# A change to a kernel

A Trainium2 kernel in raw Bass for eight cores. Each change is traced through the code before it is run; then its result is given, and at the end why.

## The reference

~~~python
import math
import jax, jax.numpy as jnp
from jax import lax
import numpy as np
D_MODEL = 1024
BATCH = 16
SEQ = 2048
DEPTH = 4
CHUNK = 64
D_MIX = D_MODEL
LRU_HEADS = 8
LRU_WIDTH = D_MIX // 2
LRU_HEAD_DIM = LRU_WIDTH // LRU_HEADS
SC_GROUPS = 8
SC_WIDTH = D_MIX - LRU_WIDTH
SC_GROUP_DIM = SC_WIDTH // SC_GROUPS
LRU_CONV = 4
SC_CONV = 3
MLP_CONV = 3
D_FF = 3 * D_MODEL
LRU_C = 8.0
IN_COLS = 2 * LRU_WIDTH + 3 * SC_WIDTH
EPS = 1e-6
kernel_name = "hybrid_rglru_shortconv_convffn_trunk"
def rms_norm(x, g):
    xf = x.astype(jnp.float32)
    y = xf * lax.rsqrt(jnp.mean(xf * xf, axis=-1, keepdims=True) + EPS)
    return (y * g.astype(jnp.float32)).astype(x.dtype)
def causal_dwconv(x, w, b=None):
    k_width = w.shape[0]
    s = x.shape[1]
    xp = jnp.pad(x, ((0, 0), (k_width - 1, 0), (0, 0)))
    y = xp[:, 0:s] * w[0]
    for k in range(1, k_width):
        y = y + xp[:, k:k + s] * w[k]
    if b is not None:
        y = y + b
    return y
def block_diag_linear(x, w, b):
    bsz, s, _ = x.shape
    h, dh, _ = w.shape
    xh = x.reshape(bsz, s, h, dh)
    y = jnp.einsum('bshd,hde->bshe', xh, w) + b
    return y.reshape(bsz, s, h * dh)
def linear_scan(a, b):
    def combine(left, right):
        a_l, b_l = left
        a_r, b_r = right
        return a_l * a_r, a_r * b_l + b_r
    _, h = lax.associative_scan(combine, (a, b), axis=1)
    return h
def rg_lru(x, w_a, b_a, w_x, b_x, lam):
    xf = x.astype(jnp.float32)
    r = jax.nn.sigmoid(block_diag_linear(xf, w_a.astype(jnp.float32), b_a.astype(jnp.float32)))
    i = jax.nn.sigmoid(block_diag_linear(xf, w_x.astype(jnp.float32), b_x.astype(jnp.float32)))
    log_a = -LRU_C * r * jax.nn.softplus(-lam.astype(jnp.float32))
    a = jnp.exp(log_a)
    mult = jnp.sqrt(jnp.clip(-jnp.expm1(2.0 * log_a), 0.0, None))
    h = linear_scan(a, mult * (i * xf))
    return h.astype(x.dtype)
def setup_inputs(seed: int = 0) -> dict:
    key = jax.random.key(seed)
    ks = jax.random.split(key, 24)
    f32 = jnp.float32
    def nrm(k, shape, fan_in):
        return jax.random.normal(k, shape, f32) * (fan_in ** -0.5)
    def gain(k, shape):
        return 1.0 + 0.05 * jax.random.normal(k, shape, f32)
    def bias(k, shape):
        return 0.01 * jax.random.normal(k, shape, f32)
    u = jax.random.uniform(ks[7], (DEPTH, LRU_WIDTH), f32, 0.9, 0.999)
    s = u ** (1.0 / LRU_C)
    lam = jnp.log(s) - jnp.log1p(-s)
    return {
        "x": jax.random.normal(ks[0], (BATCH, SEQ, D_MODEL), f32),
        "norm1_g": gain(ks[1], (DEPTH, D_MODEL)),
        "w_in": nrm(ks[2], (DEPTH, D_MODEL, IN_COLS), D_MODEL),
        "lru_conv_w": nrm(ks[3], (DEPTH, LRU_CONV, LRU_WIDTH), LRU_CONV),
        "lru_conv_b": bias(ks[4], (DEPTH, LRU_WIDTH)),
        "lru_w_a": nrm(ks[5], (DEPTH, LRU_HEADS, LRU_HEAD_DIM, LRU_HEAD_DIM), LRU_HEAD_DIM),
        "lru_b_a": bias(ks[6], (DEPTH, LRU_HEADS, LRU_HEAD_DIM)),
        "lru_w_x": nrm(ks[8], (DEPTH, LRU_HEADS, LRU_HEAD_DIM, LRU_HEAD_DIM), LRU_HEAD_DIM),
        "lru_b_x": bias(ks[9], (DEPTH, LRU_HEADS, LRU_HEAD_DIM)),
        "lru_lambda": lam,
        "sc_conv_w": nrm(ks[10], (DEPTH, SC_CONV, SC_WIDTH), SC_CONV),
        "lru_out_g": gain(ks[11], (DEPTH, LRU_WIDTH)),
        "sc_out_g": gain(ks[12], (DEPTH, SC_WIDTH)),
        "w_out": nrm(ks[13], (DEPTH, D_MIX, D_MODEL), D_MIX),
        "norm2_g": gain(ks[14], (DEPTH, D_MODEL)),
        "mlp_w_up": nrm(ks[15], (DEPTH, D_MODEL, D_FF), D_MODEL),
        "mlp_w_gate": nrm(ks[16], (DEPTH, D_MODEL, D_FF), D_MODEL),
        "mlp_conv_w": nrm(ks[17], (DEPTH, MLP_CONV, D_FF), MLP_CONV),
        "mlp_conv_b": bias(ks[18], (DEPTH, D_FF)),
        "mlp_w_down": nrm(ks[19], (DEPTH, D_FF, D_MODEL), D_FF),
        "final_g": gain(ks[20], (D_MODEL,)),
    }
def reference(x, norm1_g, w_in, lru_conv_w, lru_conv_b, lru_w_a, lru_b_a, lru_w_x, lru_b_x,
              lru_lambda, sc_conv_w, lru_out_g, sc_out_g, w_out, norm2_g, mlp_w_up, mlp_w_gate,
              mlp_conv_w, mlp_conv_b, mlp_w_down, final_g):
    h = x
    for l in range(DEPTH):
        u = rms_norm(h, norm1_g[l])
        proj = jnp.einsum('bsd,dc->bsc', u, w_in[l])
        o = 0
        lru_x = proj[..., o:o + LRU_WIDTH]; o += LRU_WIDTH
        lru_gate = proj[..., o:o + LRU_WIDTH]; o += LRU_WIDTH
        sc_b = proj[..., o:o + SC_WIDTH]; o += SC_WIDTH
        sc_c = proj[..., o:o + SC_WIDTH]; o += SC_WIDTH
        sc_v = proj[..., o:o + SC_WIDTH]
        xa = causal_dwconv(lru_x, lru_conv_w[l], lru_conv_b[l])
        ya = rg_lru(xa, lru_w_a[l], lru_b_a[l], lru_w_x[l], lru_b_x[l], lru_lambda[l])
        ya = ya * jax.nn.gelu(lru_gate, approximate=True)
        yb = sc_b * causal_dwconv(sc_c * sc_v, sc_conv_w[l])
        y = jnp.concatenate([rms_norm(ya, lru_out_g[l]), rms_norm(yb, sc_out_g[l])], axis=-1)
        h = h + jnp.einsum('bsc,cd->bsd', y, w_out[l])
        v = rms_norm(h, norm2_g[l])
        up = jnp.einsum('bsd,df->bsf', v, mlp_w_up[l])
        gate = jnp.einsum('bsd,df->bsf', v, mlp_w_gate[l])
        act = jax.nn.gelu(causal_dwconv(up, mlp_conv_w[l], mlp_conv_b[l]), approximate=True) * gate
        h = h + jnp.einsum('bsf,fd->bsd', act, mlp_w_down[l])
    return rms_norm(h, final_g)
~~~

## The kernel

This version passes the check below. Parts that the changes do not touch are left out, as marked.

~~~python
import numpy as np
from contextlib import ExitStack
import concourse.bass as bass
import concourse.mybir as mybir
from concourse.bass_utils import run_bass_kernel_spmd
F32 = mybir.dt.float32
BF16 = mybir.dt.bfloat16
AF = mybir.ActivationFunctionType
ALU = mybir.AluOpType
D = 1024
S = 2048
L = 4
NCORES = 8
SPC = 2
N = 512
NTS = S // N
KC = D // 128
NF = 24
EPS = 1e-6
SLOT = 1024
PIECE = 4 * SLOT
NPA = 7
NPM = 18
P_G1, P_CW, P_CB, P_BA, P_BX, P_LAM, P_SW, P_GA, P_GB, P_G2, P_MW, P_MB, P_FG = (
    0, 8, 24, 28, 32, 36, 40, 52, 56, 60, 68, 140, 164)
P_MD, P_M1, P_LD, P_L1, P_L2, P_SD, P_S1, NPV = 172, 220, 244, 256, 264, 268, 276, 280
SET_G = "gelu_apprx_tanh_and_others"
SET_E = "natural_log_exp_and_others"
class Eng:
    def __init__(self, name, h, sem, is_dma=False):
        self.name, self.h, self.sem, self.is_dma = name, h, sem, is_dma
        self.count = 0
        self.known = {}
        self.snaps = {}
class Buf:
    __slots__ = ("name", "w", "r", "ap")
    def __init__(self, name, ap=None):
        self.name = name
        self.ap = ap
        self.w = None
        self.r = {}
class Sched:
    def _deps(self, reads, writes):
        deps = {}
        def add(e, t):
            if e.is_dma:
                t = e.count
            if t > deps.get(e, 0):
                deps[e] = t
        for b in reads:
            if b.w is not None:
                add(*b.w)
        for b in writes:
            if b.w is not None:
                add(*b.w)
            for e, t in b.r.items():
                add(e, t)
        return deps
    def _wait(self, eng, deps):
        order = sorted(deps.items(), key=lambda it: it[0].is_dma)
        for e, t in order:
            if e is eng and eng.name == "pe":
                continue
            if t > eng.known.get(e, 0):
                eng.h.wait_ge(e.sem, t)
                self._learn(eng, e, t)
    def _learn(self, eng, e, t):
        known = eng.known
        if t > known.get(e, 0):
            known[e] = t
        for x, u in e.snaps.get(t, {}).items():
            if u > known.get(x, 0):
                known[x] = u
    def _mark(self, eng, tk, reads, writes):
        for b in reads:
            if tk > b.r.get(eng, 0):
                b.r[eng] = tk
        for b in writes:
            b.w = (eng, tk)
            b.r = {}
    def op(self, eng, reads, writes, fn):
        self._wait(eng, self._deps(reads, writes))
        ins = fn()
        eng.count += 1
        ins.then_inc(eng.sem, 1)
        eng.snaps[eng.count] = {x: u for x, u in eng.known.items() if x is not eng}
        self._mark(eng, eng.count, reads, writes)
    def dma(self, q, chan, reads, writes, fn):
        self._wait(q, self._deps(reads, writes))
        ins = fn()
        chan.count += 16
        ins.then_inc(chan.sem, 16)
        chan.snaps[chan.count] = {x: u for x, u in q.known.items() if x is not chan}
        self._mark(chan, chan.count, reads, writes)
class Pool:
    def __init__(self, name, bufs):
        self.name, self.bufs = name, bufs
        self.at = [0.0] * len(bufs)
        self.free = [True] * len(bufs)
    def best(self):
        i = None
        for k, f in enumerate(self.free):
            if f and (i is None or self.at[k] < self.at[i]):
                i = k
        return i
class Val:
    __slots__ = ("pool", "slot", "buf", "last_w", "since", "left", "end")
    def __init__(self, pool=None, buf=None):
        self.pool, self.buf = pool, buf
        self.slot = None
        self.last_w = None
        self.since = []
        self.left = 0
        self.end = 0.0
    @property
    def ap(self):
        return self.buf.ap
class Task:
    __slots__ = ("eng", "occ", "lat", "uses", "outs", "fn", "aset", "lane", "seq", "npred", "succ", "ready",
                 "start", "xfer", "tail")
class Graph:
    def __init__(self):
        self.tasks = []
    def add(self, eng, cost, uses, outs, fn, aset=None, lane=0, xfer=0.0, after=(), behind=None):
        t = Task()
        t.eng, (t.occ, t.lat) = eng, cost
        t.uses, t.outs, t.fn, t.aset, t.lane = uses, outs, fn, aset, lane
        t.seq = len(self.tasks)
        t.succ, t.npred, t.ready, t.xfer, t.tail = [], 0, 0.0, xfer, []
        if behind is not None:
            behind.tail.append(t)
            t.npred += 1
        preds = {}
        for v in uses:
            if v.last_w is not None:
                preds[v.last_w.seq] = v.last_w
        for v in outs:
            if v.last_w is not None:
                preds[v.last_w.seq] = v.last_w
            for r in v.since:
                preds[r.seq] = r
        for p in after:
            preds[p.seq] = p
        preds.pop(t.seq, None)
        for p in preds.values():
            p.succ.append(t)
            t.npred += 1
        for v in uses:
            v.since.append(t)
        for v in outs:
            v.last_w = t
            v.since = []
        for v in set(uses) | set(outs):
            v.left += 1
        self.tasks.append(t)
        return t
TABLE = 1.3
HOLD = 6.0
MARGIN = {0: 0.4, 1: 0.25}
def arrange(graph):
    engines = ("pe", "act", "dve", "pool", "sp")
    ready = {e: [] for e in engines}
    free = {e: 0.0 for e in engines}
# ... lines 164 to 170 left out
    def begin(t):
        at = t.ready
        if t.eng == "pe":
            at += MARGIN[t.lane]
        for v in t.outs:
            if v.pool is not None and v.slot is None:
                i = v.pool.best()
                if i is None:
                    return None
                if v.pool.at[i] > at:
                    at = v.pool.at[i]
        return at
# ... lines 183 to 207 left out
    while left:
# ... lines 209 to 247 left out
        for s in t.succ:
# ... lines 249 to 252 left out
            if s.npred == 0:
                ready[s.eng].append(s)
                touched.add(s.eng)
        for s in t.tail:
            if at > s.ready:
                s.ready = at
            s.npred -= 1
            if s.npred == 0:
                ready[s.eng].append(s)
                touched.add(s.eng)
        for x in touched:
            picks[x] = choose(x)
    graph.span = max(free.values())
    graph.busy = busy
    return order
C_MM = 0.2165
A_PS, A_PSB, A_PSS, A_SB, A_SBB, A_TINY = (0.50, 0.68), (0.59, 0.77), (0.68, 0.86), (0.54, 0.72), (0.71, 0.89), (0.18, 0.34)
G_TT = (1.2, 1.4)
FIRST = "dve"
HOW = ("dve", "dve", "dve")
V_TT, V_ST, V_SCAN, V_TINY = (0.61, 0.78), (0.67, 0.84), (1.20, 1.38), (0.11, 0.26)
def build_nc():
    nc = bass.Bass("TRN2", target_bir_lowering=False)
    es = ExitStack()
    def dram(name, shape, dt=F32, kind="ExternalInput"):
        return nc.dram_tensor(name, shape, dt, kind=kind).ap()
    xT = dram("xT", [SPC, D, S])
    pvec = dram("pvec", [128, L, NPV])
    bdw = dram("bdw", [128, L * 1024])
    w_a = dram("w_a", [L, NPA, 128, PIECE])
    w_m = dram("w_m", [L, NPM, 128, PIECE])
    yT = dram("yT", [SPC, D, S], kind="ExternalOutput")
    ca = dram("ca", [L, NPA, 128, PIECE], BF16, "Internal")
    cm = dram("cm", [L, NPM, 128, PIECE], BF16, "Internal")
    def sb(name, shape, dt=F32):
        return es.enter_context(nc.sbuf_tensor(name, shape, dt))
    def sem(name):
        return es.enter_context(nc.semaphore(name))
    eng = {
        "pe": Eng("pe", nc.tensor, sem("s_pe")),
        "act": Eng("act", nc.scalar, sem("s_act")),
        "dve": Eng("dve", nc.vector, sem("s_dve")),
        "pool": Eng("pool", nc.gpsimd, sem("s_pool")),
        "sp": Eng("sp", nc.sync, sem("s_sp")),
    }
    sc = Sched()
    def chan(name):
        return Eng(name, None, sem("c_" + name), is_dma=True)
    NTA, NTM, NRM, NRA = 13, 4, 5, 3
    h_sb = [sb(f"h{s}", [128, KC, N]) for s in range(SPC)]
    v_sb = [sb(f"v{s}", [128, KC, N], BF16) for s in range(SPC)]
    act_sb = sb("actb", [128, NF, N], BF16)
    yy_sb = sb("yy", [128, KC, N], BF16)
# ... lines 306 to 327 left out
    ps_t = [es.enter_context(nc.psum_tensor(f"ps{i}", [128, N], F32)) for i in range(8)]
    def pool(name, tiles):
        return Pool(name, [Buf(f"{name}{i}", t) for i, t in enumerate(tiles)])
# ... lines 331 to 333 left out
    p_rm, p_ra = pool("rm", rm_sb), pool("ra", ra_sb)
    def fixed(name):
        return Val(buf=Buf(name))
    hv = [[fixed(f"h{s}_{k}") for k in range(KC)] for s in range(SPC)]
    vv = [[fixed(f"v{s}_{k}") for k in range(KC)] for s in range(SPC)]
    av = [fixed(f"a{f}") for f in range(NF)]
    yv = [fixed(f"y{k}") for k in range(KC)]
    v_tlu = [[fixed(f"tlu{s}_{f}") for f in range(NF)] for s in range(SPC)]
    v_tll = [[fixed(f"tll{s}_{j}") for j in range(4)] for s in range(SPC)]
    v_tlc = [[fixed(f"tlc{s}_{j}") for j in range(4)] for s in range(SPC)]
    v_cru = [[fixed(f"cru{s}_{l}") for l in range(L)] for s in range(SPC)]
    v_crl = [[fixed(f"crl{s}_{l}") for l in range(L)] for s in range(SPC)]
    v_crc = [[fixed(f"crc{s}_{l}") for l in range(L)] for s in range(SPC)]
    v_sth = [[[fixed(f"sth{s}_{l}_{j}") for j in range(4)] for l in range(L)] for s in range(SPC)]
    v_scr, v_pv, v_der, v_tmp, v_cst, v_ones = (fixed(n) for n in
                                               ("scr", "pv", "der", "tmp", "cst", "ones"))
    v_bd = [fixed(f"bd{l}") for l in range(L)]
    v_ca = [[fixed(f"ca{l}_{p}") for p in range(NPA)] for l in range(L)]
    v_cm = [[fixed(f"cm{l}_{p}") for p in range(NPM)] for l in range(L)]
    c_pv, c_bd = chan("pv"), [chan(f"bd{l}") for l in range(L)]
    c_x = [[chan(f"x{s}_{k}") for k in range(KC)] for s in range(SPC)]
    c_rm, c_sm = [chan(f"rm{i}") for i in range(NRM)], [chan(f"sm{i}") for i in range(NRM)]
    c_rf = [chan(f"rf{i}") for i in range(NRM)]
    c_ru = [chan(f"ru{i}") for i in range(NRA)]
    c_ra, c_sa = [chan(f"ra{i}") for i in range(NRA)], [chan(f"sa{i}") for i in range(NRA)]
    c_out = [chan(f"out{i}") for i in range(NTA)]
    g = Graph()
    def bufs(vals):
        return [v.buf for v in vals]
    def op(e, cost, reads, writes, fn, aset=None, lane=0):
        def go():
            sc.op(eng[e], bufs(reads), bufs(writes), fn)
        return g.add(e, cost, reads, writes, go, aset, lane)
    def mm(n, reads, bank, pairs, lane, start=True, stop=True, after=()):
        def go():
            pe = eng["pe"]
            sc._wait(pe, sc._deps(bufs(reads), [bank.buf]))
            ins = None
            for i, (lhsT, rhs) in enumerate(pairs()):
                ins = nc.tensor.matmul(bank.ap[:, :], lhsT, rhs, start=(start and i == 0),
                                       stop=(stop and i == n - 1))
            pe.count += 1
            ins.then_inc(pe.sem, 1)
            pe.snaps[pe.count] = {x: u for x, u in pe.known.items() if x is not pe}
            sc._mark(pe, pe.count, bufs(reads), [bank.buf])
        occ = n * C_MM
        g.add("pe", (occ, occ + 0.25), reads, [bank], go, None, lane, 0.0, after)
    def dma(q, ch, reads, writes, fn, xfer, lane=0, behind=None):
        def go():
            sc.dma(eng[q], ch(), bufs(reads), bufs(writes), fn)
        return g.add(q, (0.55, 0.6) if q == "pool" else (0.08, 0.1), reads, writes, go, None, lane, xfer, (), behind)
    def pcol(l, c):
        return pv_sb[:, l, c:c + 1]
    def dcol(l, i, j):
        return der_sb[:, l, i, j:j + 1]
    vec, sca, ten = nc.vector, nc.scalar, nc.tensor
    def stt(reads, writes, out, in0, scalar, in1, op0=ALU.mult, op1=ALU.add, lane=0, cost=V_ST):
        op("dve", cost, reads, writes, lambda: vec.scalar_tensor_tensor(
            out=out(), in0=in0(), scalar=scalar, in1=in1(), op0=op0, op1=op1), None, lane)
    def tt(reads, writes, out, in0, in1, alu, lane=0, cost=V_TT):
        return op("dve", cost, reads, writes, lambda: vec.tensor_tensor(out=out(), in0=in0(), in1=in1(), op=alu), None, lane)
    def act(reads, writes, out, in_, func, cost, aset=None, lane=0, bias=None, scale=None):
        kw = {}
        if bias is not None:
            kw["bias"] = bias
        if scale is not None:
            kw["scale"] = scale
        op("act", cost, reads, writes, lambda: sca.activation(out=out(), in_=in_(), func=func, **kw), aset, lane)
    dma("sp", lambda: c_pv, [], [v_pv], lambda: nc.sync.dma_start(out=pv_sb[:, :, :], in_=pvec), 1.0)
    def load_x(s, t, held=()):
        for k in range(KC):
            dma("sp", lambda k=k: c_x[s][k], list(held), [hv[s][k]], lambda k=k: nc.sync.dma_start(
                out=h_sb[s][:, k, :], in_=xT[s, k * 128:(k + 1) * 128, t * N:(t + 1) * N]), 0.9)
# ... lines 407 to 411 left out
    lam = pv_sb[:, :, P_LAM:P_LAM + 4]
    op("act", A_TINY, [v_pv], [v_tmp], lambda: sca.activation(
        out=tmp_sb[:, :, :], in_=lam, func=AF.Exp, scale=-1.0), SET_E)
    op("act", A_TINY, [v_tmp, v_cst], [v_tmp], lambda: sca.activation(
        out=tmp_sb[:, :, :], in_=tmp_sb[:, :, :], func=AF.Ln, bias=cst_sb[:, 1:2], scale=1.0), SET_E)
    for idx, col in ((0, P_BA), (1, P_BX)):
        op("dve", V_TINY, [v_pv], [v_der], lambda idx=idx, col=col: vec.tensor_scalar(
            out=der_sb[:, :, idx, :], in0=pv_sb[:, :, col:col + 4], scalar1=0.5, scalar2=None, op0=ALU.mult))
    for idx, mul in ((2, 4.0), (3, -4.0)):
        op("dve", V_TINY, [v_tmp], [v_der], lambda idx=idx, mul=mul: vec.tensor_scalar(
            out=der_sb[:, :, idx, :], in0=tmp_sb[:, :, :], scalar1=mul, scalar2=None, op0=ALU.mult))
    def halves(ap):
        return ap.rearrange("p (a b) -> p a b", b=2048)
    def load_bd(l, held):
        dma("pool", lambda: c_bd[l], held, [v_bd[l]], lambda: nc.gpsimd.dma_start(
            out=bd_sb[:, l, :, :, :].rearrange("p g j c -> p (g j c)"), in_=bdw[:, l * 1024:(l + 1) * 1024]), 1.8)
    last = {}
    def ring(first, l, count, pl, src, cache, vc, cl, cs, lane, cf):
        out = []
        for p in range(count):
            if first:
                early = lane == 0 and l == 0
                pool_, land, keep = (p_rm, c_rf, c_sm) if early and p >= NRA else (pl, cf, cs)
                v = Val(pool=pool_)
                behind = last.get("first" if l == 0 else pl)
                held = [hv[0][5]] if early and p == 0 else []
                d = dma("pool", lambda v=v, land=land: land[v.slot], held, [v], lambda v=v, p=p: nc.gpsimd.dma_start(
                    out=halves(v.ap[:, :]), in_=halves(src[l, p])), 6.2, lane, behind)
                last[pl] = last["first"] = d
                if lane == 0 and p == 0:
                    load_bd(l, [])
                if early and p == NRA:
                    load_x(1, 0, [v])
                dma("sp", lambda v=v, keep=keep: keep[v.slot], [v], [vc[l][p]], lambda v=v, p=p: nc.sync.dma_start(
                    out=cache[l, p], in_=v.ap[:, :]), 3.2, lane)
            else:
                v = Val(pool=pl)
                behind = last.get(pl)
                last[pl] = dma("sp", lambda v=v: cl[v.slot], [vc[l][p]], [v], lambda v=v, p=p: nc.sync.dma_start(
                    out=v.ap[:, :], in_=cache[l, p]), 3.2, lane, behind)
            out.append(v)
        return out
    def wslot(pieces, i, c):
        v = pieces[i // 4]
        o = (i % 4) * SLOT + c * 128
        return v.ap[:, o:o + 128]
    def stats(srcs, scale, lane=0, how="pool"):
        n = len(srcs)
        e, cost_add = ((nc.gpsimd, G_TT) if how == "pool" else (nc.vector, V_TT))
        acc = Val(pool=p_ac) if how != "pe" else None
        bank = Val(pool=p_ps) if how == "pe" else None
        prev = None
        for i, (sv, ap, cost) in enumerate(srcs):
            q = Val(pool=p_sq)
            act([sv], [q], lambda q=q: q.ap[:, :], lambda ap=ap: ap, AF.Square, cost, None, lane)
            if how == "pe":
                mm(1, [v_ones, q], bank, lambda q=q: [(ones_sb[:, :], q.ap[:, :])], lane, i == 0, i == n - 1)
                continue
            if i == 0:
                prev = q
                continue
            out = acc if i < n - 1 else Val(pool=p_sq)
            op(how, cost_add, [prev, q], [out], lambda a=prev, b=q, o=out: e.tensor_tensor(
                out=o.ap[:, :], in0=a.ap[:, :], in1=b.ap[:, :], op=ALU.add), None, lane)
            prev = out
        if how != "pe":
            bank = Val(pool=p_ps)
            mm(1, [v_ones, prev], bank, lambda: [(ones_sb[:, :], prev.ap[:, :])], lane)
        rs = Val(pool=p_ta)
        act([bank, v_cst], [rs], lambda: rs.ap[:, :], lambda: bank.ap[:, :], AF.Ln, A_PSB, SET_E, lane,
            bias=cst_sb[:, 0:1], scale=scale)
        act([rs], [rs], lambda: rs.ap[:, :], lambda: rs.ap[:, :], AF.Exp, A_SB, SET_E, lane, scale=-0.5)
        return rs
    def norm_h(s, l, gcol, how):
        rs = stats([(hv[s][k], h_sb[s][:, k, :], A_SB) for k in range(KC)], 1.0 / D, how=how)
        for k in range(KC):
            stt([hv[s][k], rs, v_pv], [vv[s][k]], lambda k=k: v_sb[s][:, k, :], lambda k=k: h_sb[s][:, k, :],
                pcol(l, gcol + k), lambda: rs.ap[:, :], ALU.mult, ALU.mult)
    done = []
    def phase_a(s, t, l):
        first = s == 0 and t == 0
        w = ring(first, l, NPA, p_ra, w_a, ca, v_ca, c_ra, c_sa, 0, c_ru)
        norm_h(s, l, P_G1, ("pe" if l == 0 else HOW[0]) if t == 0 else HOW[0])
        def proj(j, blk):
            bank = Val(pool=p_ps)
            i = j * 5 + blk
            mm(KC, [w[i // 4]] + vv[s], bank,
                lambda: [(wslot(w, i, k), v_sb[s][:, k, :]) for k in range(KC)], 0, after=window)
            return bank
        for j in range(4):
            window = done[-2] if len(done) > 1 else ()
            bl = proj(j, 0)
            x = Val(pool=p_ta)
            if t < NTS - 1:
                act([bl], [v_tll[s][j]], lambda j=j: tl_lx[s][:, j, :], lambda bl=bl: bl.ap[:, N - 3:N], AF.Copy, A_TINY)
            act([bl, v_pv], [x], lambda x=x: x.ap[:, :], lambda bl=bl: bl.ap[:, :], AF.Identity, A_PSS,
                bias=pcol(l, P_CB + j), scale=pcol(l, P_CW + j * 4 + 3))
            for k in (2, 1, 0):
# ... lines 510 to 573 left out
        if t < NTS - 1:
            def small(reads, writes, out, in0, in1, alu):
                tt(reads, writes, lambda: out, lambda: in0, lambda: in1, alu, cost=V_TINY)
            tl, cr = tl_lx[s], cr_lx[s][:, l, :, :]
            small(v_tll[s] + [v_pv], [v_crl[s][l]], cr, tl[:, :, :],
                  pv_sb[:, l, P_LD:P_LD + 12].rearrange("p (j c) -> p j c", c=3), ALU.mult)
            s8 = scr[:, 0:8].rearrange("p (j c) -> p j c", c=2)
            small(v_tll[s] + [v_pv], [v_scr], s8, tl[:, :, 1:3],
                  pv_sb[:, l, P_L1:P_L1 + 8].rearrange("p (j c) -> p j c", c=2), ALU.mult)
            small([v_scr], [v_crl[s][l]], cr[:, :, 0:2], cr[:, :, 0:2], s8, ALU.add)
            s4 = scr[:, 8:12].rearrange("p (j c) -> p j c", c=1)
            small(v_tll[s] + [v_pv], [v_scr], s4, tl[:, :, 2:3],
                  pv_sb[:, l, P_L2:P_L2 + 4].rearrange("p (j c) -> p j c", c=1), ALU.mult)
            small([v_scr], [v_crl[s][l]], cr[:, :, 0:1], cr[:, :, 0:1], s4, ALU.add)
            tl, cr = tl_cv[s], cr_cv[s][:, l, :, :]
            small(v_tlc[s] + [v_pv], [v_crc[s][l]], cr, tl[:, :, :],
                  pv_sb[:, l, P_SD:P_SD + 8].rearrange("p (j c) -> p j c", c=2), ALU.mult)
            small(v_tlc[s] + [v_pv], [v_scr], s4, tl[:, :, 1:2],
                  pv_sb[:, l, P_S1:P_S1 + 4].rearrange("p (j c) -> p j c", c=1), ALU.mult)
            small([v_scr], [v_crc[s][l]], cr[:, :, 0:1], cr[:, :, 0:1], s4, ALU.add)
        for grp, gcol in ((1, P_GB), (0, P_GA)):
            rs = stats([(yv[grp * 4 + j], yy_sb[:, grp * 4 + j, :], A_SB) for j in range(4)], 1.0 / 512, how=FIRST if first else HOW[1])
            for j in range(4):
                k = grp * 4 + j
                stt([yv[k], rs, v_pv], [yv[k]], lambda k=k: yy_sb[:, k, :], lambda k=k: yy_sb[:, k, :],
                    pcol(l, gcol + j), lambda rs=rs: rs.ap[:, :], ALU.mult, ALU.mult)
        for oc in range(KC):
            bank = Val(pool=p_ps)
            i = 20 + oc
            mm(KC, [w[i // 4]] + yv, bank, lambda i=i: [(wslot(w, i, k), yy_sb[:, k, :]) for k in range(KC)], 0)
            tt([bank, hv[s][oc]], [hv[s][oc]], lambda oc=oc: h_sb[s][:, oc, :], lambda oc=oc: h_sb[s][:, oc, :],
               lambda bank=bank: bank.ap[:, :], ALU.add)
        norm_h(s, l, P_G2, FIRST if first else HOW[2])
    def phase_m(s, t, l):
        first = s == 0 and t == 0
        w = ring(first, l, NPM, p_rm, w_m, cm, v_cm, c_rm, c_sm, 1, c_rf)
        gates = {}
        def up(f, which):
            bank = Val(pool=p_ps)
            i = 2 * f + which
            mm(KC, [w[i // 4]] + vv[s], bank,
                lambda: [(wslot(w, i, k), v_sb[s][:, k, :]) for k in range(KC)], 1)
            return bank
        def pre(f):
            b = up(f, 0)
            a = Val(pool=p_tm)
            if t < NTS - 1:
                act([b], [v_tlu[s][f]], lambda: tl_up[s][:, f, :], lambda: b.ap[:, N - 2:N], AF.Copy, A_TINY, lane=1)
            act([b, v_pv], [a], lambda: a.ap[:, :], lambda: b.ap[:, :], AF.Identity, A_PSS, lane=1,
                bias=pcol(l, P_MB + f), scale=pcol(l, P_MW + f * 3 + 2))
            for k in (1, 0):
                o = 2 - k
                stt([b, a, v_pv], [a], lambda o=o: a.ap[:, o:N], lambda o=o: b.ap[:, 0:N - o],
                    pcol(l, P_MW + f * 3 + k), lambda o=o: a.ap[:, o:N], lane=1)
            if t > 0:
                tt([a, v_cru[s][l]], [a], lambda: a.ap[:, 0:2], lambda: a.ap[:, 0:2],
                   lambda: cr_up[s][:, l, f, :], ALU.add, lane=1, cost=V_TINY)
            act([a], [a], lambda: a.ap[:, :], lambda: a.ap[:, :], AF.Gelu_apprx_tanh, A_SB, SET_G, lane=1)
            return a
        def post(f, a):
            b = up(f, 1)
            tt([a, b], [av[f]], lambda: act_sb[:, f, :], lambda: a.ap[:, :], lambda: b.ap[:, :], ALU.mult, lane=1)
        held = {}
        for f in range(NF):
            held[f] = pre(f)
            if f > 0:
                post(f - 1, held[f - 1])
        post(NF - 1, held[NF - 1])
        if t < NTS - 1:
            tl, cr = tl_up[s], cr_up[s][:, l, :, :]
            tt(v_tlu[s] + [v_pv], [v_cru[s][l]], lambda: cr, lambda: tl[:, :, :],
               lambda: pv_sb[:, l, P_MD:P_MD + 48].rearrange("p (f c) -> p f c", c=2), ALU.mult, lane=1, cost=V_TINY)
            s24 = scr[:, 0:NF].rearrange("p (f c) -> p f c", c=1)
            tt(v_tlu[s] + [v_pv], [v_scr], lambda: s24, lambda: tl[:, :, 1:2],
               lambda: pv_sb[:, l, P_M1:P_M1 + 24].rearrange("p (f c) -> p f c", c=1), ALU.mult, lane=1, cost=V_TINY)
            tt([v_scr], [v_cru[s][l]], lambda: cr[:, :, 0:1], lambda: cr[:, :, 0:1], lambda: s24, ALU.add, lane=1,
               cost=V_TINY)
        for oc in range(KC):
            bank = Val(pool=p_ps)
            for lo, hi in ((0, 16), (16, 24)):
                sl = sorted({(48 + oc * 3 + f // 8) // 4 for f in range(lo, hi)})
                mm(hi - lo, [w[i] for i in sl] + av[lo:hi], bank, lambda lo=lo, hi=hi, oc=oc: [
                    (wslot(w, 48 + oc * 3 + f // 8, f % 8), act_sb[:, f, :]) for f in range(lo, hi)],
                    1, lo == 0, hi == NF)
            tt([bank, hv[s][oc]], [hv[s][oc]], lambda oc=oc: h_sb[s][:, oc, :], lambda oc=oc: h_sb[s][:, oc, :],
               lambda bank=bank: bank.ap[:, :], ALU.add, lane=1)
    def final(s, t):
        alone = s == 1 and t == NTS - 1
        if alone:
            op("act", A_TINY, [v_cst], [v_tmp], lambda: sca.activation(
                out=tmp_sb[:, 0, 0:1], in_=cst_sb[:, 1:2], func=AF.Exp), SET_E)
        rs = stats([(hv[s][k], h_sb[s][:, k, :], A_SB) for k in range(KC)], 1.0 / D, how="pe" if alone else HOW[0])
        for k in range(KC):
            o = Val(pool=p_ta)
            if alone:
                act([hv[s][k], v_pv], [o], lambda o=o: o.ap[:, :], lambda k=k: h_sb[s][:, k, :], AF.Copy, A_SBB,
                    scale=pcol(0, P_FG + k))
                e = ("dve", nc.vector, V_TT) if k % 3 else ("pool", nc.gpsimd, (1.25, 1.45))
                op(e[0], e[2], [o, rs], [o], lambda o=o, e=e: e[1].tensor_tensor(
                    out=o.ap[:, :], in0=o.ap[:, :], in1=rs.ap[:, :], op=ALU.mult))
            else:
                stt([hv[s][k], rs, v_pv], [o], lambda o=o: o.ap[:, :], lambda k=k: h_sb[s][:, k, :],
                    pcol(0, P_FG + k), lambda: rs.ap[:, :], ALU.mult, ALU.mult)
            dma("sp", lambda o=o: c_out[o.slot], [o], [], lambda o=o, k=k: nc.sync.dma_start(
                out=yT[s, k * 128:(k + 1) * 128, t * N:(t + 1) * N], in_=o.ap[:, :]), 0.9)
        if t < NTS - 1:
            load_x(s, t + 1)
    for t in range(NTS):
        for l in range(L):
            phase_a(0, t, l)
            if l > 0 or t > 0:
                phase_m(1, t if l > 0 else t - 1, (l - 1) % L)
                if l == 0:
                    final(1, t - 1)
            phase_a(1, t, l)
            phase_m(0, t, l)
            if l == L - 1:
                final(0, t)
    phase_m(1, NTS - 1, L - 1)
    final(1, NTS - 1)
    order = arrange(g)
    for t in order:
        if isinstance(t, str):
            sca.preload_act_table_set(t)
        else:
            t.fn()
    for c in c_out:
        if c.count:
            nc.sync.wait_ge(c.sem, c.count)
    es.close()
    nc_graph.append((g, order))
    return nc
nc_graph = []
def pack_params(inp):
    pv = np.zeros((128, L, NPV), np.float32)
    def ch(v, n):
        return np.ascontiguousarray(v.reshape(n, 128).T)
    for l in range(L):
# ... lines 712 to 744 left out
BLK_OFFS = (0, 512, 1536, 2048, 1024)
# ... lines 746 to 765 left out
    def pieces(x, n):
        return np.ascontiguousarray(x.reshape(L, n, 4, 128, 1024).transpose(0, 1, 3, 2, 4)).reshape(L, n, 128, PIECE)
# ... lines 768 to 775 left out
_NC_CACHE = {}
# ... lines 777 to 797 left out
~~~

## The check

Each version is built for the chip and then run in the instruction-level simulator with its race detector on. The run must end, and the outputs must be finite and agree with the reference within bounds. A version can fail by a data race, a semaphore race, a deadlock, NaN or inf, wrong values, a read of memory that it has not written, or a refusal by the build. The simulator fills memory that was never written with NaN and refuses most reads of bytes that still belong to an earlier tile.

## Change 1, to the kernel above

~~~diff
--- before.py
+++ after.py
@@ -14,6 +14,7 @@
 SPC = 2
 N = 512
 NTS = S // N
+PAIR = 2
 KC = D // 128
 NF = 24
 EPS = 1e-6
@@ -30,6 +31,7 @@
     def __init__(self, name, h, sem, is_dma=False):
         self.name, self.h, self.sem, self.is_dma = name, h, sem, is_dma
         self.count = 0
+        self.ordered = False
         self.known = {}
         self.snaps = {}
 class Buf:
@@ -43,7 +45,7 @@
     def _deps(self, reads, writes):
         deps = {}
         def add(e, t):
-            if e.is_dma:
+            if e.is_dma and not e.ordered:
                 t = e.count
             if t > deps.get(e, 0):
                 deps[e] = t
@@ -85,8 +87,8 @@
         ins.then_inc(eng.sem, 1)
         eng.snaps[eng.count] = {x: u for x, u in eng.known.items() if x is not eng}
         self._mark(eng, eng.count, reads, writes)
-    def dma(self, q, chan, reads, writes, fn):
-        self._wait(q, self._deps(reads, writes))
+    def dma(self, q, chan, reads, writes, fn, pace=()):
+        self._wait(q, self._deps(list(reads) + list(pace), writes))
         ins = fn()
         chan.count += 16
         ins.then_inc(chan.sem, 16)
@@ -121,7 +123,7 @@
 class Graph:
     def __init__(self):
         self.tasks = []
-    def add(self, eng, cost, uses, outs, fn, aset=None, lane=0, xfer=0.0, after=(), behind=None):
+    def add(self, eng, cost, uses, outs, fn, aset=None, lane=0, xfer=0.0, after=(), behind=None, pace=()):
         t = Task()
         t.eng, (t.occ, t.lat) = eng, cost
         t.uses, t.outs, t.fn, t.aset, t.lane = uses, outs, fn, aset, lane
@@ -141,6 +143,9 @@
                 preds[r.seq] = r
         for p in after:
             preds[p.seq] = p
+        for v in pace:
+            if v.last_w is not None:
+                preds[v.last_w.seq] = v.last_w
         preds.pop(t.seq, None)
         for p in preds.values():
             p.succ.append(t)
@@ -268,7 +273,6 @@
 C_MM = 0.2165
 A_PS, A_PSB, A_PSS, A_SB, A_SBB, A_TINY = (0.50, 0.68), (0.59, 0.77), (0.68, 0.86), (0.54, 0.72), (0.71, 0.89), (0.18, 0.34)
 G_TT = (1.2, 1.4)
-FIRST = "dve"
 HOW = ("dve", "dve", "dve")
 V_TT, V_ST, V_SCAN, V_TINY = (0.61, 0.78), (0.67, 0.84), (1.20, 1.38), (0.11, 0.26)
 def build_nc():
@@ -284,6 +288,7 @@
     yT = dram("yT", [SPC, D, S], kind="ExternalOutput")
     ca = dram("ca", [L, NPA, 128, PIECE], BF16, "Internal")
     cm = dram("cm", [L, NPM, 128, PIECE], BF16, "Internal")
+    hs = dram("hs", [SPC, PAIR, D, N], F32, "Internal")
     def sb(name, shape, dt=F32):
         return es.enter_context(nc.sbuf_tensor(name, shape, dt))
     def sem(name):
@@ -350,6 +355,12 @@
     v_bd = [fixed(f"bd{l}") for l in range(L)]
     v_ca = [[fixed(f"ca{l}_{p}") for p in range(NPA)] for l in range(L)]
     v_cm = [[fixed(f"cm{l}_{p}") for p in range(NPM)] for l in range(L)]
+    v_hs = [[[fixed(f"hs{s}_{t}_{k}") for k in range(KC)] for t in range(PAIR)] for s in range(SPC)]
+    v_turn = [fixed(f"turn{i}") for i in range(2)]
+    c_hs = [[chan(f"hs{s}_{k}") for k in range(KC)] for s in range(SPC)]
+    c_bg = [chan(f"bg{i}") for i in range(2)]
+    for c in c_bg:
+        c.ordered = True
     c_pv, c_bd = chan("pv"), [chan(f"bd{l}") for l in range(L)]
     c_x = [[chan(f"x{s}_{k}") for k in range(KC)] for s in range(SPC)]
     c_rm, c_sm = [chan(f"rm{i}") for i in range(NRM)], [chan(f"sm{i}") for i in range(NRM)]
@@ -378,10 +389,10 @@
             sc._mark(pe, pe.count, bufs(reads), [bank.buf])
         occ = n * C_MM
         g.add("pe", (occ, occ + 0.25), reads, [bank], go, None, lane, 0.0, after)
-    def dma(q, ch, reads, writes, fn, xfer, lane=0, behind=None):
+    def dma(q, ch, reads, writes, fn, xfer, lane=0, behind=None, pace=()):
         def go():
-            sc.dma(eng[q], ch(), bufs(reads), bufs(writes), fn)
-        return g.add(q, (0.55, 0.6) if q == "pool" else (0.08, 0.1), reads, writes, go, None, lane, xfer, (), behind)
+            sc.dma(eng[q], ch(), bufs(reads), bufs(writes), fn, bufs(pace))
+        return g.add(q, (0.55, 0.6) if q == "pool" else (0.08, 0.1), reads, writes, go, None, lane, xfer, (), behind, pace)
     def pcol(l, c):
         return pv_sb[:, l, c:c + 1]
     def dcol(l, i, j):
@@ -426,24 +437,26 @@
         dma("pool", lambda: c_bd[l], held, [v_bd[l]], lambda: nc.gpsimd.dma_start(
             out=bd_sb[:, l, :, :, :].rearrange("p g j c -> p (g j c)"), in_=bdw[:, l * 1024:(l + 1) * 1024]), 1.8)
     last = {}
-    def ring(first, l, count, pl, src, cache, vc, cl, cs, lane, cf):
+    def ring(k, l, count, pl, src, cache, vc, cl, cs, lane, cf):
         out = []
         for p in range(count):
-            if first:
-                early = lane == 0 and l == 0
+            early = lane == 0 and k == 0
+            fresh = early or (lane == 1 and (k == 0 or (k == 1 and p < 12)))
+            kept = early or (lane == 1 and (k == 1 or p >= 12))
+            if fresh:
                 pool_, land, keep = (p_rm, c_rf, c_sm) if early and p >= NRA else (pl, cf, cs)
                 v = Val(pool=pool_)
-                behind = last.get("first" if l == 0 else pl)
                 held = [hv[0][5]] if early and p == 0 else []
-                d = dma("pool", lambda v=v, land=land: land[v.slot], held, [v], lambda v=v, p=p: nc.gpsimd.dma_start(
-                    out=halves(v.ap[:, :]), in_=halves(src[l, p])), 6.2, lane, behind)
+                d = dma("pool", lambda v=v, land=land: land[v.slot], [], [v], lambda v=v, p=p: nc.gpsimd.dma_start(
+                    out=halves(v.ap[:, :]), in_=halves(src[l, p])), 6.2, lane, last.get("first"), held)
                 last[pl] = last["first"] = d
-                if lane == 0 and p == 0:
+                if early and p == 0:
                     load_bd(l, [])
                 if early and p == NRA:
                     load_x(1, 0, [v])
-                dma("sp", lambda v=v, keep=keep: keep[v.slot], [v], [vc[l][p]], lambda v=v, p=p: nc.sync.dma_start(
-                    out=cache[l, p], in_=v.ap[:, :]), 3.2, lane)
+                if kept:
+                    dma("sp", lambda v=v, keep=keep: keep[v.slot], [v], [vc[l][p]], lambda v=v, p=p: nc.sync.dma_start(
+                        out=cache[l, p], in_=v.ap[:, :]), 3.2, lane)
             else:
                 v = Val(pool=pl)
                 behind = last.get(pl)
@@ -451,6 +464,17 @@
                     out=v.ap[:, :], in_=cache[l, p]), 3.2, lane, behind)
             out.append(v)
         return out
+    todo = [(l, src, cache, vc, p) for l in range(1, L)
+            for src, cache, vc, n in ((w_a, ca, v_ca, NPA), (w_m, cm, v_cm, NPM)) for p in range(n)]
+    def convert(pace):
+        if not todo:
+            return
+        l, src, cache, vc, p = todo.pop(0)
+        i = len(todo) % 2
+        last["first"] = dma("pool", lambda: c_bg[i], [], [vc[l][p], v_turn[i]], lambda: nc.gpsimd.dma_start(
+            out=halves(cache[l, p]), in_=halves(src[l, p])), 6.2, 1, last["first"], pace)
+        if p == 0 and src is w_a:
+            load_bd(l, [])
     def wslot(pieces, i, c):
         v = pieces[i // 4]
         o = (i % 4) * SLOT + c * 128
@@ -488,10 +512,9 @@
             stt([hv[s][k], rs, v_pv], [vv[s][k]], lambda k=k: v_sb[s][:, k, :], lambda k=k: h_sb[s][:, k, :],
                 pcol(l, gcol + k), lambda: rs.ap[:, :], ALU.mult, ALU.mult)
     done = []
-    def phase_a(s, t, l):
-        first = s == 0 and t == 0
-        w = ring(first, l, NPA, p_ra, w_a, ca, v_ca, c_ra, c_sa, 0, c_ru)
-        norm_h(s, l, P_G1, ("pe" if l == 0 else HOW[0]) if t == 0 else HOW[0])
+    def phase_a(k, s, t, l):
+        w = ring(k, l, NPA, p_ra, w_a, ca, v_ca, c_ra, c_sa, 0, c_ru)
+        norm_h(s, l, P_G1, "pe" if k < 2 else HOW[0])
         def proj(j, blk):
             bank = Val(pool=p_ps)
             i = j * 5 + blk
@@ -592,7 +615,7 @@
                   pv_sb[:, l, P_S1:P_S1 + 4].rearrange("p (j c) -> p j c", c=1), ALU.mult)
             small([v_scr], [v_crc[s][l]], cr[:, :, 0:1], cr[:, :, 0:1], s4, ALU.add)
         for grp, gcol in ((1, P_GB), (0, P_GA)):
-            rs = stats([(yv[grp * 4 + j], yy_sb[:, grp * 4 + j, :], A_SB) for j in range(4)], 1.0 / 512, how=FIRST if first else HOW[1])
+            rs = stats([(yv[grp * 4 + j], yy_sb[:, grp * 4 + j, :], A_SB) for j in range(4)], 1.0 / 512, how=HOW[1])
             for j in range(4):
                 k = grp * 4 + j
                 stt([yv[k], rs, v_pv], [yv[k]], lambda k=k: yy_sb[:, k, :], lambda k=k: yy_sb[:, k, :],
@@ -603,10 +626,9 @@
             mm(KC, [w[i // 4]] + yv, bank, lambda i=i: [(wslot(w, i, k), yy_sb[:, k, :]) for k in range(KC)], 0)
             tt([bank, hv[s][oc]], [hv[s][oc]], lambda oc=oc: h_sb[s][:, oc, :], lambda oc=oc: h_sb[s][:, oc, :],
                lambda bank=bank: bank.ap[:, :], ALU.add)
-        norm_h(s, l, P_G2, FIRST if first else HOW[2])
-    def phase_m(s, t, l):
-        first = s == 0 and t == 0
-        w = ring(first, l, NPM, p_rm, w_m, cm, v_cm, c_rm, c_sm, 1, c_rf)
+        norm_h(s, l, P_G2, HOW[2])
+    def phase_m(k, s, t, l):
+        w = ring(k, l, NPM, p_rm, w_m, cm, v_cm, c_rm, c_sm, 1, c_rf)
         gates = {}
         def up(f, which):
             bank = Val(pool=p_ps)
@@ -638,6 +660,8 @@
             held[f] = pre(f)
             if f > 0:
                 post(f - 1, held[f - 1])
+                if k > 1 and f % (2 if k < 4 else 3) == 1:
+                    convert([av[f - 1]])
         post(NF - 1, held[NF - 1])
         if t < NTS - 1:
             tl, cr = tl_up[s], cr_up[s][:, l, :, :]
@@ -660,7 +684,7 @@
     def final(s, t):
         alone = s == 1 and t == NTS - 1
         if alone:
-            op("act", A_TINY, [v_cst], [v_tmp], lambda: sca.activation(
+            op("act", A_TINY, [v_cst, av[NF - 1]], [v_tmp], lambda: sca.activation(
                 out=tmp_sb[:, 0, 0:1], in_=cst_sb[:, 1:2], func=AF.Exp), SET_E)
         rs = stats([(hv[s][k], h_sb[s][:, k, :], A_SB) for k in range(KC)], 1.0 / D, how="pe" if alone else HOW[0])
         for k in range(KC):
@@ -668,29 +692,39 @@
             if alone:
                 act([hv[s][k], v_pv], [o], lambda o=o: o.ap[:, :], lambda k=k: h_sb[s][:, k, :], AF.Copy, A_SBB,
                     scale=pcol(0, P_FG + k))
-                e = ("dve", nc.vector, V_TT) if k % 3 else ("pool", nc.gpsimd, (1.25, 1.45))
-                op(e[0], e[2], [o, rs], [o], lambda o=o, e=e: e[1].tensor_tensor(
-                    out=o.ap[:, :], in0=o.ap[:, :], in1=rs.ap[:, :], op=ALU.mult))
+                tt([o, rs], [o], lambda o=o: o.ap[:, :], lambda o=o: o.ap[:, :], lambda: rs.ap[:, :], ALU.mult)
             else:
                 stt([hv[s][k], rs, v_pv], [o], lambda o=o: o.ap[:, :], lambda k=k: h_sb[s][:, k, :],
                     pcol(0, P_FG + k), lambda: rs.ap[:, :], ALU.mult, ALU.mult)
             dma("sp", lambda o=o: c_out[o.slot], [o], [], lambda o=o, k=k: nc.sync.dma_start(
                 out=yT[s, k * 128:(k + 1) * 128, t * N:(t + 1) * N], in_=o.ap[:, :]), 0.9)
-        if t < NTS - 1:
-            load_x(s, t + 1)
-    for t in range(NTS):
-        for l in range(L):
-            phase_a(0, t, l)
-            if l > 0 or t > 0:
-                phase_m(1, t if l > 0 else t - 1, (l - 1) % L)
-                if l == 0:
-                    final(1, t - 1)
-            phase_a(1, t, l)
-            phase_m(0, t, l)
-            if l == L - 1:
-                final(0, t)
-    phase_m(1, NTS - 1, L - 1)
-    final(1, NTS - 1)
+    steps = [(s, t, l) for l in range(L) for t in range(PAIR) for s in range(SPC)]
+    steps += [(s, t, l) for t in range(PAIR, NTS) for l in range(L) for s in range(SPC)]
+    def swap(k):
+        s, t, l = steps[k]
+        if l == L - 1:
+            final(s, t)
+        if k + 2 >= len(steps):
+            return
+        _, t2, l2 = steps[k + 2]
+        if (t2, l2) == (t, l + 1):
+            return
+        if l < L - 1:
+            for c in range(KC):
+                dma("sp", lambda c=c: c_hs[s][c], [hv[s][c]], [v_hs[s][t][c]], lambda c=c: nc.sync.dma_start(
+                    out=hs[s, t, c * 128:(c + 1) * 128, :], in_=h_sb[s][:, c, :]), 0.9)
+        if l2 == 0:
+            load_x(s, t2)
+            return
+        for c in range(KC):
+            dma("sp", lambda c=c: c_x[s][c], [v_hs[s][t2][c]], [hv[s][c]], lambda c=c: nc.sync.dma_start(
+                out=h_sb[s][:, c, :], in_=hs[s, t2, c * 128:(c + 1) * 128, :]), 0.9)
+    for k in range(len(steps) + 1):
+        if k < len(steps):
+            phase_a(k, *steps[k])
+        if k > 0:
+            phase_m(k - 1, *steps[k - 1])
+            swap(k - 1)
     order = arrange(g)
     for t in order:
         if isinstance(t, str):
~~~

### Trace

1. The hunks, in order.
   - `PAIR = 2` is new, and `Eng.ordered` is False by default.
   - `_deps` keeps the recorded tick for ordered channels.
   - `Sched.dma` and `Graph.add` take `pace`, a dependence on the last writer only.
   - `FIRST` goes away.
   - DRAM `hs` [2, 2, 1024, 512] is added, with `v_hs`, `v_turn`, `c_hs` and `c_bg` (two ordered channels).
   - `ring` takes the step index `k` and splits into `fresh` and `kept`.
   - `todo` and `convert` are new: DRAM-to-DRAM conversions of the weights of layers 1 to 3 into `ca` and `cm`.
   - `phase_a` and `phase_m` take `k`, and `phase_m` calls `convert`.
   - `final` reads `av[NF - 1]` as an ordering operand and moves a Pool multiply to Vector.
   - The main loop becomes `steps` with `swap`.

2. Could two transfers on one ordered channel overlap, so that an old tick is met by mixed increments? `convert` writes `v_turn[i]`. The second transfer on `c_bg[0]` therefore finds `v_turn[0].w = (c_bg[0], 16)` and Pool waits for 16 before issuing it. The Trainium skill's DMA page says that only the full increment means the data has landed, and that two DMAs in flight on one semaphore can satisfy a wait falsely. Here at most one is in flight per channel, so tick 16 belongs to the first alone. `c_bg[1]` behaves the same way. The writes list `[vc[l][p], v_turn[i]]` closes this one.

3. Is the conversion itself legal? Source `src` is F32 in DRAM, the destination is BF16 in DRAM, and it is issued by `nc.gpsimd.dma_start`. The Trainium skill's DMA page ties a cast to the gpsimd path, so the engine is right. Both sides use `halves` on [128, 4096], giving [128, 2, 2048] each, so the shapes agree.

4. Layer 0 through `ring`.
   - k=0, lane 0: `early` is true, so 7 pieces are fresh and kept, and `ca[0]` is complete.
   - k=0, lane 1: 18 are fresh, and `kept` holds only for p >= 12, so `cm[0, 12..17]` is written.
   - k=1, lane 0: all 7 are read from `ca[0]`, written at k=0.
   - k=1, lane 1: p 0..11 are fresh and kept, which writes `cm[0, 0..11]`. p 12..17 are read from the cache, written at k=0.
   - k=2 and k=3: everything is read from complete caches.
   Layer 0 has a writer ahead of every read.

5. The step order. `steps[0..3]` are (0,0,0), (1,0,0), (0,1,0), (1,1,0), and `steps[4] = (0,0,1)`. The loop adds `phase_a(k)` and then `phase_m(k - 1)`. Around the layer change the graph receives A3, M2, A4, M3, A5, M4. A4 is the first reader of `ca[1]`, and M4 is the first reader of `cm[1]`.

6. How many conversions precede A4? The call is guarded by `if k > 1 and f % (2 if k < 4 else 3) == 1` inside `if f > 0`. `k` there is the parameter of `phase_m`, because the `for k in (1, 0)` is local to `pre`. M0 and M1 call none. M2 calls at f = 1, 3, 5, 7, 9, 11, 13, 15, 17, 19, 21, 23, which is 12 calls. `todo` begins with the 7 pieces of `w_a[1]`, then the 18 of `w_m[1]`. After M2, `ca[1, 0..6]` and `cm[1, 0..4]` have writers. `load_bd(1, [])` is added at the first of these, before A4. A4 is served.

7. How many precede M4? M3 (k=3, still below 4) adds 12 more: `cm[1, 5..16]`. The total is 24, while layer 1 has 7 + 18 = 25 pieces. Which entry is missing? `cm[1, 17]` is.

8. Does M4 really read it before its writer? `phase_m` calls `ring(k, l, NPM, ...)` as its first statement, before its f loop. With k=4, `fresh` is false for every p, so p=17 takes the else branch: `out=v.ap[:, :], in_=cache[l, p]` with l=1. At that point `v_cm[1][17].last_w` is None, so the read has no predecessor that writes. The piece's conversion is popped at f=1 of M4, after the read task exists.

9. Could `arrange` put that conversion first by luck? `Graph.add` puts the reader in `v.since`, and the later writer gets `for r in v.since: preds[r.seq] = r`. The conversion of `cm[1, 17]` therefore has the read as a graph predecessor, and at emission Pool waits for the read's channel too through `b.r`. The read comes first on every schedule, whatever the partly omitted `arrange` chooses. Since the two are ordered, this is not a data race.

10. Is piece 17 used? The down projection takes `wslot(w, 48 + oc * 3 + f // 8, f % 8)`. For oc=7 and f=16..23 the index is 48 + 21 + 2 = 71, and 71 // 4 = 17. It is also used at indices 68, 69 and 70. Those matmuls would take stationary values from DRAM that nothing has written; `cm` is Internal, so the host does not fill it.

11. Does the late conversion create a cycle? It waits for the read of piece 17, which needs a slot of the five-slot ring. Slots free as the up and gate matmuls and then the down projections run, and none of M4's earlier work needs that conversion. Later conversions queue behind it through `last["first"]`, so they are late but not circular on the printed lines.

12. Later layers. For k >= 4 the calls are at f = 1, 4, ..., 22, which is 8 per phase. Before A8 there are 24 + 24 = 48 against 32 needed. Before M8 there are 56 against 50. Before A12 there are 80 against 57, and before M12 more than the 75 in all. Only layer 1's last piece falls short.

13. The state swap. At k=0, `steps[2]` is (0,1,0), so `h` of t=0 goes to `hs[0, 0]` and x of t=1 is loaded with `load_x`, which waits for the store because it writes `hv`. At k=2, `steps[4]` is (0,0,1): t=1 is stored and `hs[0, 0]`, written at k=0, is reloaded. M4 is reached with sound state. At k=12, l=3 and `steps[14]` is (0,1,3), so `hs[0, 1]` is reloaded without a store, and `final` has already read `hv`. At k=14, l2 = 0 loads x for t=2. Each reload names a written `v_hs`.

14. Weighing. The certain fault is the cache read of `cm[1, 17]` in M4, one conversion short (24 of 25), on every schedule. The simulator's never-written memory holds NaN, so the same event may be reported as NaN once it reaches the matmuls of oc >= 6. The first thing met, though, is the DMA read of unwritten DRAM. The forecast is a failure by a read of memory never written, with NaN as its possible face.

Verdict before the run: it reads memory that it has not written, or goes out of bounds (chance of passing: 4 in 100).

### Result

The version produced NaN or inf.

~~~text
NonfiniteError: cm has 524288 nan elements, 100%
~~~

## Trying a fix

Steps 6 to 9 already found this fault: 24 conversions precede M4 where 25 are needed. The message names `cm`, and its 524288 elements are 128 × `PIECE` (4096), one whole piece, as a ring read of `cm[1, 17]` takes; 100% NaN means that no part was written.

~~~diff
--- before.py
+++ after.py
@@ -664,4 +664,6 @@
                     convert([av[f - 1]])
         post(NF - 1, held[NF - 1])
+        if k == 3:
+            convert([av[NF - 1]])
         if t < NTS - 1:
             tl, cr = tl_up[s], cr_up[s][:, l, :, :]
~~~

M2 and M3 now add 12 + 13 = 25 conversions, so `cm[1, 17]` has a writer before M4's `ring` adds its read. Later totals, 49 before A8, 57 before M8 and all 75 before A12, cover 32, 50 and 57. The extra call keeps `c_bg` alternating and `v_turn` holding one transfer per channel. No tile or semaphore is added. What remains is a fault that the early stop hid, in the state swap or the left-out part of `arrange`. Chance of passing: 88 in 100.

The patched version passed the check.

The pass confirms that one more conversion before M4 cures the fault: piece 17's read now has a writer to wait for. It does not show the behaviour on a chip, where the patched version was not run. The transfer that the added call makes is work the program needed, and nothing of the change is given up. Pacing it on `av[NF - 1]` starts it late in M3; an extra call at an even `f` inside the loop would serve too.

## Why change 1 failed

The rule comes from the code: a read depends only on a writer added earlier. Before the change, the `first` pass at t=0 stored each piece of every layer before later passes read it. A chip would be harmed too, since `cm` is Internal DRAM and the down projection would multiply by whatever bytes stood there (not run).

The trace in hindsight. The forecast named the right fault, though its verdict was a read of unwritten memory and the result was filed as NaN or inf, which step 14 had allowed for. Steps 6 to 9 decided it, and they hold.

The 80 of step 12 counts calls, of which only 75 make a conversion, because `todo` holds 75 pieces and `convert` then returns. The step's conclusion stands. One hedge in step 14 missed where the report would come. It placed NaN "once it reaches the matmuls of oc >= 6", while the message names `cm` itself, so the check objected at the DMA's source.

The result supports the shortage, and the patched version's pass bears it out. Neither run tests the doubts of steps 2, 11 and 13 alone, though the pass met no fault there. Step 9 mentions the partly omitted `arrange` but does not rest on it.

To carry over. When background work spread over loop trips replaces a first pass that filled a cache, count the items added before each phase's first read, including its last piece. A conversion added after the read is ordered behind it.
